# A change to a kernel

A Trainium2 kernel in Tile. Each change is traced through the code before it is run; then its result is given, and at the end why.

## The inputs

From the reference program:

~~~python
D_MODEL = 2048
BATCH = 1
SEQ = 512
DEPTH = 1
HEAD_DIM = 64
RWKV_WIDTH = 3 * D_MODEL // 8
POOL_WIDTH = D_MODEL // 4
SB_WIDTH = D_MODEL - RWKV_WIDTH - POOL_WIDTH
D_MIX = RWKV_WIDTH + POOL_WIDTH + SB_WIDTH
RWKV_HEADS = RWKV_WIDTH // HEAD_DIM
SB_HEADS = SB_WIDTH // HEAD_DIM
DECAY_RANK = 64
ICLR_RANK = 64
POOL_WINDOWS = (2, 4, 8, 16)
POOL_GROUPS = len(POOL_WINDOWS)
POOL_GROUP_WIDTH = POOL_WIDTH // POOL_GROUPS
SB_BLOCK = 128
RMS_EPS = 1e-6
GN_EPS = 64e-5
A_COLS = 4 * RWKV_WIDTH + DECAY_RANK + ICLR_RANK
B_COLS = 2 * POOL_WIDTH
C_COLS = 4 * SB_WIDTH
IN_COLS = A_COLS + B_COLS + C_COLS
_first_inputs = first_inputs
_narrow_inputs = first_inputs
DEPTH_2 = 2
CHUNK = 64
N_LEFT_CHUNKS = 8
BAND = (N_LEFT_CHUNKS + 1) * CHUNK
A_HEADS = 16
A_HEAD_DIM = 64
A_WIDTH = A_HEADS * A_HEAD_DIM
MAX_REL = 128
N_REL = 2 * MAX_REL + 1
S5_WIDTH = D_MODEL // 2
S5_GROUP = 16
S5_GROUPS = S5_WIDTH // S5_GROUP
S5_STATE = 64
DT_MIN = 0.001
DT_MAX = 0.1
EPS = 1e-6
def setup_inputs(seed=0):
    out = dict(first_inputs(seed))
    for name, value in second_inputs(seed + 1).items():
        if name != "x":
            out[name + "_2"] = value
    return out
def setup_inputs(seed=0):
    import zlib
    import numpy as np
    out = dict(_drawn_inputs(seed))
    spreads = {}
    factors = {'k_k': 7.946,
     'norm_even_g_2': 8.0,
     'w_in_even_2': 8.0,
     'rel_bias_2': 8.0,
     's5_lambda_re_2': 64.0,
     's5_lambda_im_2': 64.0,
     's5_log_dt_2': 64.0,
     's5_b_re_2': 64.0,
     's5_b_im_2': 64.0,
     's5_c_re_2': 64.0,
     's5_c_im_2': 64.0,
     's5_d_2': 8.0,
     'w_glu_2': 8.0,
     'b_glu_2': 30.462,
     'w_out_even_2': 8.0,
     'norm_odd_g_2': 8.0,
     'w_in_odd_2': 8.0,
     'b_forget_2': 8.0,
     'w_out_odd_2': 8.0}
    for name, (base, spread) in spreads.items():
        noise = np.random.default_rng([zlib.crc32(name.encode()), seed]).standard_normal(out[name].shape)
        drawn = base * np.exp(spread * noise) if base else spread * noise
        out[name] = __import__('jax').numpy.asarray(drawn.astype(out[name].dtype))
    for name, factor in factors.items():
        out[name] = (out[name] * factor).astype(out[name].dtype)
    return out
~~~

## The kernel

This version passes the check below. Parts that the changes do not touch are left out, as marked.

~~~python
import math
from contextlib import ExitStack
from collections import deque
from itertools import chain
import concourse.bass as bass
import concourse.tile as tile
from concourse import mybir
F32 = mybir.dt.float32
F32R = mybir.dt.float32r
I32 = mybir.dt.int32
BF16 = mybir.dt.bfloat16
AF = mybir.ActivationFunctionType
OP = mybir.AluOpType
PSUM = bass.MemoryType.PSUM
T = 512
KT = 16
QOFF = (512, 1024, 640, 0)
KOFF = (0, 512, 1024, 896)
BANK = ((0, 512), (512, 512), (1024, 256))
FIRST = (24,6,0)
POOL_AT = (5,5,11,11)
CHUNK = 4
RING = 4
SPLIT_AT = 1
# ... lines 25 to 31 stand in the diff
ODD_STEPS = ((4,20),16)
LAST_STEPS = ((4,16),14)
S5_STEPS = (0,10,6,16,0)
GRAM_WAIT = 2
FIRST_STEPS = 8
POOL_STEPS = 14
X_AFTER = (0,2,4,7)
NORM_AHEAD = 4
X_PRIORITY = 50
X_RING = 2
# ... lines 42 to 86 left out
def weights():
# ... lines 88 to 93 left out
    def out(name):
        first = [x for k in (0, 8) for c in (0, 1) for x in unit(name, c, k + 8, k)]
        if name == "w_out_odd_2":
            return first + units(name, *range(2, KT))
        return first + units(name, *range(2, KT - 2)) + [(name, c, k) for k in range(0, KT, CHUNK) for c in (KT - 2, KT - 1)]
# ... lines 99 to 116 left out
class Kern:
    def __init__(self, ctx, tc, A, out, dbg=None):
# ... lines 119 to 124 left out
        self.weights, self.loaded, self.parts = deque(self.plan), deque(), deque()
# ... lines 126 to 129 left out
        self.const = ctx.enter_context(tc.tile_pool(name="const", bufs=1))
        self.hl = ctx.enter_context(tc.tile_pool(name="hl", bufs=16))
        self.w = ctx.enter_context(tc.tile_pool(name="w", bufs=2))
        self.ps = ctx.enter_context(tc.tile_pool(name="ps", bufs=2, space=PSUM))
# ... lines 134 to 138 left out
    def add(self, out, a, b, eng=None):
# ... lines 140 to 142 left out
    def act(self, out, x, f, bias=None, scale=1.0):
        if bias is None:
            self.nc.scalar.activation(out, x, f, scale=scale)
        else:
            self.nc.scalar.activation(out, x, f, bias=bias, scale=scale)
    def copy(self, out, x, scale=1.0):
        self.nc.scalar.activation(out, x, AF.Copy, scale=scale)
    def split(self, hi, lo, x):
        self.copy(hi, x)
        self.sub(lo, x, hi.bitcast(F32))
# ... lines 153 to 155 left out
    def constants(self, tmp):
        nc, c = self.nc, self.const
        jp = tmp.tile([128, 128], I32, name="jp")
# ... lines 159 to 170 left out
        for h in (0, 1):
            r = slice(64 * h, 64 * h + 64)
            nc.vector.tensor_scalar(self.mk2[r, 0], jp[r, r], 0.0, None, op0=OP.is_ge)
            nc.vector.tensor_scalar(self.mk2[r, 1], jp[r, r], 0.0, -1.0 if h == 0 else 1.0, op0=OP.is_gt, op1=OP.mult)
        blk = tmp.tile([128, 128], F32, name="blk")
        nc.vector.memset(blk, 0.0)
        for h in (0, 1):
            nc.vector.memset(blk[64 * h:64 * h + 64, 64 * h:64 * h + 64], 1.0)
        mr = lambda name: c.tile([128, 128], F32R, name=name)
        self.blk_r = mr("blk_r")
        self.copy(self.blk_r, blk)
# ... lines 182 to 191 stand in the diff
        self.copy(self.ones_r, self.one.to_broadcast([128, 128]))
        self.suf_r = c.tile([128, 128], F32R, name="suf_r")
        nc.vector.tensor_scalar(self.suf_r, jp, 0.0, None, op0=OP.is_lt)
        self.omu = c.tile([128, 25], F32, name="omu")
        o, w = _PV["mu_a"]
        nc.vector.tensor_scalar(self.omu, self.pvt[:, o:o + w], -1.0, 1.0, op0=OP.mult, op1=OP.add)
        o, w = _PV["k_a"]
        self.oka = c.tile([128, 6], F32, name="oka")
        nc.vector.tensor_scalar(self.oka, self.pvt[:, o:o + w], -0.5, 1.0, op0=OP.mult, op1=OP.add)
# ... lines 201 to 214 left out
    def load_w(self, offset=200):
        if self.weights:
            name, c, k = at = self.weights.popleft()
            wr = self.w.tile([128, CHUNK, 128], F32, name="wr", bufs=RING)
            with self.tc.high_priority(offset=offset):
                self.nc.sync.dma_start(wr, self.A[name][c][:, k:k + CHUNK, :])
            self.loaded.append((at, wr))
    def split_w(self):
        if self.loaded:
# ... lines 224 to 231 left out
            else:
                self.split(wh, wl, wr)
            self.parts.append((at, wh, wl))
            self.load_w()
    def dense(self, name, c, acts, ps, k0=0, k1=None):
# ... lines 237 to 242 left out
        for k in range(k0, k1 or n):
# ... lines 244 to 246 left out
            if i == 0:
                if not self.parts:
                    self.split_w()
                w, wh, wl = self.parts.popleft()
                self.used += 1
                assert w == (name, c, k), (w, name, c, k)
            if i == SPLIT_AT:
                while len(self.parts) < self.lead and self.loaded:
                    self.split_w()
            hi, lo = acts[k]
            nc.tensor.matmul(ps, wh[:, i], hi, start=(k == 0), stop=False)
            nc.tensor.matmul(ps, wh[:, i], lo, start=False, stop=False)
            nc.tensor.matmul(ps, wl[:, i], hi, start=False, stop=(k == n - 1))
            yield
    def forget(self, w, acts, ps):
        for k, a in enumerate(acts):
            for i, x in enumerate(a):
                self.nc.tensor.matmul(ps[0:48], w[:, k], x, start=(k + i == 0), stop=(k == KT - 1 and i == 1))
            yield
    def dense_halves(self, name, units, acts, ps):
# ... lines 267 to 269 left out
        for s in (slice(0, T // 2), slice(T // 2, T)):
            for c, p in zip(units, ps):
                for k in range(n):
                    i = k % CHUNK
                    if not s.start:
                        if i == 0:
                            if not self.parts:
                                self.split_w()
                            w[c, k] = self.parts.popleft()[1:]
                        if i == SPLIT_AT:
                            while self.loaded and len(self.parts) < RING - 1:
                                self.split_w()
                    wh, wl = w[c, k - i]
                    hi, lo = acts[k]
                    nc.tensor.matmul(p[:, s], wh[:, i], hi[:, s], start=(k == 0), stop=False)
                    nc.tensor.matmul(p[:, s], wh[:, i], lo[:, s], start=False, stop=False)
                    nc.tensor.matmul(p[:, s], wl[:, i], hi[:, s], start=False, stop=(k == n - 1))
                    yield
    def pump(self, n):
        for _ in range(n):
# ... lines 290 to 294 left out
                next(self.extra, None)
    def big(self):
        return self.ps.tile([128, 512], F32, name="big", bufs=2)
    def early(self):
        return self.ps.tile([128, 512], F32, name="pa", bufs=2)
    def small(self):
        return self.ps.tile([128, 512], F32, name="sm", bufs=4)
    def ring(self, pool, name, bufs):
        return lambda dt=F32: pool.tile([128, T], dt, name=name, bufs=bufs)
# ... lines 304 to 335 stand in the diff
    def newton(self, m, y, t):
        V = self.nc.vector
        V.tensor_scalar(y, m.bitcast(I32), -0.5, 1597463007.0, op0=OP.mult, op1=OP.add)
        y = y.bitcast(F32)
        for _ in range(3):
            self.mul(t, y, y)
            V.scalar_tensor_tensor(t, t, -0.5, m, op0=OP.mult, op1=OP.mult)
            V.scalar_tensor_tensor(y, t, 1.5, y, op0=OP.add, op1=OP.mult)
        return y
    def sums(self, ps, hi, lo, mat):
        self.nc.tensor.matmul(ps, mat, hi, start=True, stop=False)
        self.nc.tensor.matmul(ps, mat, lo, start=False, stop=True)
        return ps
    def sumsq(self, pool, ssq, o, x, ring=None):
# ... lines 350 to 352 left out
        sq = ring() if ring else pool.tile([128, T], F32, name="sq", bufs=2)
        self.act(sq, x, AF.Square)
        if o < KT - 1:
            self.add(ssq, ssq, sq, eng=self.nc.gpsimd)
        return sq
    def out_operands(self, pool, yd):
        acts, tiles = [], []
        def load(k, n=KT - 1):
            while len(acts) < min(k + 1, n):
                while len(acts) + len(tiles) < min(k + 3, KT - 1):
                    tiles.append(pool.tile([128, T], F32, name="yl"))
                    self.nc.sync.dma_start(tiles[-1], yd[len(acts) + len(tiles) - 1])
                acts.append(self.operand(tiles.pop(0)))
# ... lines 366 to 369 left out
        ps = [self.big(), self.big()]
# ... lines 371 to 384 left out
    def out_last(self, x, name):
        for _ in self.stream:
            pass
        acts, ps, main = self.out_first
        acts.append(self.operand(x))
        finish(main)
        finish(self.dense(name, 1, acts, ps[1], 8))
    def make_acts(self, xs, gain=None):
        acts = []
        for k, x in enumerate(xs):
            acts.append(self.operand(x, None if gain is None else self.pv(gain, k)))
        return acts
    def operand(self, x, gain=None, eng=None, by=lambda t: t):
        hi = self.hl.tile([128, T], F32R, name="hi")
        lo = self.hl.tile([128, T], F32R, name="lo")
        if gain is None:
            self.split(by(hi), by(lo), x)
            return hi, lo
        if eng is None:
            self.copy(hi, x, scale=gain)
        else:
            eng.tensor_scalar(hi, x, gain, None, op0=OP.mult)
        self.nc.vector.scalar_tensor_tensor(lo, x, gain, hi.bitcast(F32), op0=OP.mult, op1=OP.subtract)
        return hi, lo
    def token_rs(self, pool, sums, n=4, lag=4):
        nc = self.nc
        V = nc.vector
        ps = self.early()
        for b in range(n):
            for i, s in enumerate(sums):
                nc.tensor.matmul(ps[:, b:b + 1], s[:, 128 * b:128 * b + 128], self.one, start=(i == 0),
                                 stop=(i == len(sums) - 1))
        small = lambda dt=F32: pool.tile([128, n], dt, name="nr", bufs=4)
        yield
        m = small()
        V.tensor_scalar(m, ps[:, 0:n], 1.0 / 2048, 1e-6, op0=OP.mult, op1=OP.add)
        y = self.newton(m, small(I32), small())
        for _ in range(lag):
            yield
        ps = self.early()
        for b in range(n):
            self.spread(ps[:, 128 * b:128 * b + 128], y[:, b:b + 1].to_broadcast([128, 128]))
        rs = self.const.tile([128, T], F32, name="rs", bufs=2)
        self.copy(rs[:, 0:128 * n], ps[:, 0:128 * n])
        return rs, ps
    def first(self, main, side, wait):
        out = []
        def steps():
            out.append((yield from side))
        finish(beside(main, steps(), wait))
        return out[0]
    def block1(self):
        nc, tc, A = self.nc, self.tc, self.A
        V = nc.vector
        self.pvt = self.const.tile([128, _nv], F32, name="pvt")
        yd = self.dram.tile([KT, 128, T], F32, name="y1")
        fr = ExitStack()
        self.fr = fr.enter_context(tc.tile_pool(name="fr", bufs=2))
        with tc.tile_pool(name="rk", bufs=1) as rp:
            acts = []
            tm = self.ring(rp, "tm", 9)
            xs = [self.fr.tile([128, 8, 3, 64], F32, name="RKV") for _ in range(2)]
            xs.append(rp.tile([128, 2, 8, 3, 64], F32, name="GT").rearrange("p a c x t -> p (a c) x t"))
            xs += [self.fr.tile([128, 8, 2, 64], F32, name="BK") for _ in range(2)]
# ... lines 449 to 451 left out
            ps = [self.small() for _ in FIRST]
# ... lines 453 to 459 left out
            def norm():
                sq = None
                for o in range(KT):
                    sq = self.sumsq(rp, ssq, o, xs[o], tm)
                    for _ in range(SQUARE_RATE):
                        yield
                self.add(ssq, ssq, sq)
                return (yield from self.token_rs(rp, [ssq], lag=RS_LAG_1))
            def main():
# ... lines 469 to 471 left out
                for i in range(n * KT):
# ... lines 473 to 475 left out
                    while len(acts) < min(KT, CHUNK * (j // (n * CHUNK)) + min(CHUNK, j % (n * CHUNK) + 1)):
                        acts.append(self.operand(xs[len(acts)], self.pv("norm_g", len(acts))))
# ... lines 478 to 482 left out
            with tc.manual_schedule(engines={nc.sync.engine}):
                nc.sync.dma_start(self.pvt, A["pv"])
                load(X_FIRST)
                with tc.tile_pool(name="tmp", bufs=1) as tmp:
                    self.constants(tmp)
                rs, _ = self.first(main(), norm(), SQUARE_WAIT)
            self.where = 0
            self.pre = {("w_in", c): t for c, t in zip(FIRST, ps)}
            self.rwkv(rp, tm, yd, acts, rs)
        with ExitStack() as st:
            fr = st.enter_context(fr)
            yl = st.enter_context(tc.tile_pool(name="yl", bufs=4))
            par = st.enter_context(tc.tile_pool(name="par", bufs=1))
            with tc.tile_pool(name="sb", bufs=2) as sp:
                tm = self.ring(sp, "tm", 8)
# ... lines 498 to 504 left out
    def out_proj(self, yl, yd, W, xold, gain, name, after, prep=False):
        nc, A = self.nc, self.A
        xd = self.dram.tile([KT, 128, T], F32, name=name)
        with ExitStack() as st:
# ... lines 509 to 515 left out
            if forget:
# ... lines 517 to 519 left out
                for i in (0, 16):
                    self.copy(wf[:, :, i:i + 16], w)
# ... lines 522 to 524 left out
            for o in range(KT):
                while len(xts) < 2 and o + len(xts) < KT:
                    xts.append(op.tile([128, T], F32, name="xr", bufs=X_RING))
                    with self.tc.high_priority(offset=X_PRIORITY):
                        self.nc.sync.dma_start(xts[-1], xold[o + len(xts) - 1])
                if not pss and o < KT - 2:
                    pss.append(self.big())
                    for _ in self.dense(W, o, acts, pss[0]):
                        next(steps, None)
                elif not pss:
                    pss = [self.big(), self.big()]
                    for k in range(0, KT, CHUNK):
                        for i in (0, 1):
                            for n, _ in enumerate(self.dense(W, o + i, acts, pss[i], k, k + CHUNK)):
                                next(steps, None)
                                n = k + n - 1
                                if i and 0 <= n < KT - 2:
                                    new.append(self.operand(xs[n], self.pv(gain, n)))
# ... lines 543 to 545 left out
                xs.append(xn)
# ... lines 547 to 549 left out
                sq = self.sumsq(op, ssq, o, xn)
                if o >= KT - 2:
                    new.append(self.operand(xn, self.pv(gain, o)))
# ... lines 553 to 555 left out
            for at, ps in zip(after, (self.small(), self.big())):
                main.append(self.forget(wf, new, ps) if at[0] == "w_forget_2" else self.dense(*at, new, ps))
                self.pre[at] = ps
            self.add(ssq, ssq, sq)
            rs, _ = self.first(chain(*main), self.token_rs(op, [ssq], lag=RS_LAG), RS_WAIT[forget])
        return xd, new, rs
    def softmax(self, pool, S, bias, n0):
        nc = self.nc
        V = nc.vector
# ... lines 565 to 567 left out
        for b in range(4):
            t, o, n = S[b]
            V.tensor_tensor_reduce(Pm[:, QOFF[b]:QOFF[b] + n], t[:, o:o + n], bias(b), 1.0, -3e38, OP.add, OP.max,
                                   mx[:, b:b + 1])
        V.tensor_scalar(mx, mx, -1.0, None, op0=OP.mult)
        for b in range(4):
            n = 128 * b + 128
            d = Pm[:, QOFF[b]:QOFF[b] + n]
            nc.scalar.activation(d, d, AF.Exp, bias=mx[:, b:b + 1], accum_out=sm[:, b:b + 1])
# ... lines 577 to 583 left out
    def parts_of(self, ring, x):
        hi, lo = ring(F32R), ring(F32R)
        self.split(hi, lo, x)
        return hi, lo
# ... lines 588 to 592 left out
    def turn(self, Pm, PT, lo=None):
        nc = self.nc
        ps = [self.small() for _ in range(3)]
# ... lines 596 to 600 left out
        for (o, n), t in zip(BANK, ps):
            self.copy(PT[:, o:o + n], t[:, 0:n])
            if lo is not None:
                self.sub(lo[:, o:o + n], t[:, 0:n], PT[:, o:o + n].bitcast(F32))
    def stacked_q(self, pool, q):
        out = []
        for p in (0, 1):
            h, o = slice(64 * p, 64 * p + 64), slice(64 - 64 * p, 128 - 64 * p)
            t = pool.tile([128, T], F32R, name="q2", bufs=2)
            self.copy(t[h], q[h])
            self.sub(t[o], q[h], t[h].bitcast(F32))
            out.append(t)
        return out
    def second_parts(self, pool):
        self.kl = [pool.tile([128, T], F32R, name="kl%d" % p, bufs=1) for p in (0, 1)]
        for p, t in enumerate(self.kl):
            self.nc.gpsimd.memset(t[64 - 64 * p:128 - 64 * p].bitcast(F32), 0.0)
    def stacked_k(self, pool, k):
        out = []
        for p, lo in enumerate(self.kl):
            h, o = slice(64 * p, 64 * p + 64), slice(64 - 64 * p, 128 - 64 * p)
            t = pool.tile([128, T], F32R, name="k2", bufs=2)
            self.copy(t[h], k[h])
            self.sub(lo[h], k[h], t[h].bitcast(F32))
            self.copy(t[o], k[h])
            out.append((t, lo))
        return out
    def scores(self, out, p, a, b, q2, k2, flip):
        for i, k in enumerate(k2[p]):
# ... lines 630 to 632 left out
    def qblocks(self):
        z = [self.small() for _ in range(3)]
        return [(z[QOFF[b] // 512], QOFF[b] % 512, 128 * b + 128) for b in range(4)]
    def even(self, xd, acts, rs):
        nc, tc, A = self.nc, self.tc, self.A
        V = nc.vector
        W = "w_in_even_2"
        yd = self.dram.tile([KT, 128, T], F32, name="y2")
        with tc.tile_pool(name="yl", bufs=4) as yl:
            with tc.tile_pool(name="ys", bufs=8) as ysp:
                ys = []
                with tc.tile_pool(name="ye", bufs=16) as yp:
                    y = []
                    with tc.tile_pool(name="s5", bufs=2) as ep:
# ... lines 647 to 672 left out
                    with tc.tile_pool(name="ev", bufs=2) as ep:
# ... lines 674 to 676 left out
                        def front(j):
# ... lines 678 to 681 left out
                            tb = []
                            for p in (0, 1):
                                tb.append(ep.tile([128, 512], F32, name="tb", bufs=4))
# ... lines 685 to 711 left out
                        for j in range(8):
                            q, k, v, tb = ready.pop(j)
# ... lines 714 to 766 left out
    def s5_params(self, keep, pool):
        nc, A = self.nc, self.A
        V = nc.vector
# ... lines 770 to 816 left out
        self.act(cn, ang, AF.Sin, scale=0.5)
        for _ in range(4):
# ... lines 819 to 857 left out
        sq = [(self.s5er, self.s5ei)]
# ... lines 859 to 862 left out
        for i in range(8):
            gs = slice(4 * i, 4 * i + 4)
            fr, fi = (pool.tile([128, 4, 128], F32, name=x, bufs=1) for x in ("fr", "fi"))
# ... lines 866 to 878 left out
    def s5_prep(self, pool):
        nc, A = self.nc, self.A
        V = nc.vector
# ... lines 882 to 921 left out
        for f in range(4):
            gs = slice(8 * f, 8 * f + 8)
            wide = lambda t: t[:, gs, None].to_broadcast([128, 8, 16])
            Br, Bi, Cn = (pool.tile([128, 8, 16], F32, name="s5b", bufs=6) for _ in range(3))
            yield from self.cmul(Br, Bi, wide(cr), wide(ci), bc[:, 0, gs], bc[:, 1, gs], tmw)
            Cr, Ci = bc[:, 2, gs], bc[:, 3, gs]
            V.tensor_scalar(Cn, Ci, -1.0, None, op0=OP.mult)
            AB = yield from expand((3, 2, 1, 0), Br, Bi, False, wide)
            for _ in range(POOL_STEPS):
                yield
            g = self.small()
# ... lines 933 to 938 left out
            V.tensor_tensor(kt, wide(dsk), md[:, None, :].to_broadcast([128, 8, 16]), op=OP.mult)
# ... lines 940 to 944 left out
            for i in (0, 1):
                for q in range(2):
                    g = self.small()
# ... lines 948 to 951 left out
                    self.copy(w, g)
                    yield
                    self.nc.sync.dma_start(self.s5w[2 * f + q, :, i, :], w)
            CA = yield from expand((1, 2, 3, 4), Cr, Ci, True, wide)
# ... lines 956 to 964 left out
    def s5_tile(self, ep, U, k3, ysp, i, ys):
        nc = self.nc
        V = nc.vector
        P = nc.gpsimd
        gs = slice(4 * i, 4 * i + 4)
# ... lines 970 to 976 left out
        for a in (0, 1):
            h = slice(64 * a, 64 * a + 64)
            self.copy(k3[h, :, a].rearrange("p q (c t) -> p q t c", t=4), kr[h].rearrange("p q (t c) -> p q t c", t=4))
        fr, fi = (ph[:, x].rearrange("p (g m) -> p g m", g=4) for x in (0, 1))
        rh = ep.tile([128, 4, 128], F32, name="rh", bufs=1)
        self.copy(rh, self.s5rho[:, gs, None].to_broadcast([128, 4, 128]))
        P.memset(rh[:, :, 0:1], 0.0)
        self.pump(S5_STEPS[0 if i else 1])
        wr, wi = self.small(), self.small()
# ... lines 986 to 989 left out
        tm = lambda: ep.tile([128, 512], F32, name="s5", bufs=7)
        zr, zi, a, b = (tm() for _ in range(4))
        self.mul(zr, wr, f(fr))
        self.mul(a, wi, f(fi))
        self.mul(zi, wi, f(fr))
# ... lines 995 to 1001 left out
        for p, q, op in ((zr, zi, OP.subtract), (zi, zr, OP.add)):
# ... lines 1003 to 1006 left out
            self.mul(c, p, fr[:, :, 0:127])
            self.mul(d, q, fi[:, :, 0:127])
            self.tt(x[:, :, 1:128], c, d, op, P)
            X.append(x)
        self.pump(S5_STEPS[3])
        g = self.small()
# ... lines 1013 to 1024 left out
        ys.append(y)
    def odd(self, xd, acts, rs):
        nc, tc, A = self.nc, self.tc, self.A
        V = nc.vector
        W = "w_in_odd_2"
        yd = self.dram.tile([KT, 128, T], F32, name="y3")
        yl = self.ctx.enter_context(tc.tile_pool(name="yl", bufs=4))
        with tc.tile_pool(name="od", bufs=2) as ep:
                tm, qk = self.ring(ep, "tm", 3), self.ring(ep, "qk", 4)
                gr = self.ring(ep, "gate", 3)
                ps = self.pre.pop(("w_forget_2", 0))
                f = tm()
                self.copy(f[0:16], ps[32:48])
# ... lines 1038 to 1045 left out
                self.act(l, l, AF.Exp, scale=-1.0)
                self.act(l, l, AF.Ln, bias=1.0)
                V.scalar_tensor_tensor(f, f, 0.0, l, op0=OP.min, op1=OP.subtract)
                cum = ep.tile([16, T], F32, name="cum", bufs=1)
                on = ep.tile([16, T], F32, name="on", bufs=1)
# ... lines 1051 to 1059 left out
                def columns():
                    ps = self.small()
# ... lines 1062 to 1066 left out
                def front(h):
                    q = yield from self.projected(tm, h, acts, rs, W, scale=1.0 / math.sqrt(128))
# ... lines 1069 to 1082 left out
                def gate(h, v):
                    vt = []
                    def turn():
                        vt.append(self.token_major(ep, v, parts=True))
                        yield
                    z = yield from beside(self.projected(gr, 48 + h, acts, rs, W, scale=0.5), turn(), 2)
# ... lines 1089 to 1092 left out
                for h in range(16):
# ... lines 1094 to 1101 left out
                    P = self.softmax(ep, S, lambda b: D[:, QOFF[b]:QOFF[b] + 128 * b + 128], wait[0][0])
# ... lines 1103 to 1107 left out
                    o = self.small()
# ... lines 1109 to 1120 left out
        with tc.tile_pool(name="fin", bufs=3) as op:
# ... lines 1122 to 1125 left out
            for o in range(KT - 2):
# ... lines 1127 to 1136 left out
                self.copy(xn, xn, scale=self.pv("final_norm_g_2", o))
            units = KT - 2, KT - 1
            xts = []
            for o in units:
                xts.append(op.tile([128, T], F32, name="xr"))
# ... lines 1142 to 1147 left out
            def add(i, s):
                xn = x[:, units[i], s]
                self.add(xn, ps[i][:, s], xts[i][:, s])
                sq = op.tile([128, T], F32, name="sq", bufs=2)[:, s]
                self.act(sq, xn, AF.Square)
                if i == 0:
                    self.add(ssq[:, s], ssq[:, s], sq, eng=nc.gpsimd)
                self.copy(xn, xn, scale=self.pv("final_norm_g_2", units[i]))
                return sq
            def scale(s, r, every, *groups):
# ... lines 1158 to 1165 left out
            a, b = slice(0, T // 2), slice(T // 2, T)
# ... lines 1167 to 1169 left out
            sq = add(1, a)
            steps(FINAL_STEPS)
            rs = self.first((steps(1) for _ in range(KT - FINAL_STEPS)), self.token_rs(op, [ssq[:, a], sq], 2, FINAL_LAG), 0)
            add(0, b)
            for _ in scale(a, rs, 2, *((o, o + 4) for o in range(0, KT, 4))):
                steps(4)
            finish(main)
            sq = add(1, b)
            rs = finish(self.token_rs(op, [ssq[:, b], sq], 2, 0))
            finish(scale(b, rs, 4, (0, 2), (2, 6), (6, 10), (10, 14), (14, 16)))
    def shifted(self, ring, c, acts, rs, out=None, scale=None):
        nc = self.nc
        t = yield from self.projected(ring, c, acts, rs, scale=scale)
        if out is None:
            out = ring()
        self.copy(out, t, scale=self.omu[:, c:c + 1])
# ... lines 1186 to 1188 left out
    def projected(self, ring, c, acts, rs, w="w_in", scale=None, order=None):
        ps = self.pre.pop((w, c), None)
# ... lines 1191 to 1193 left out
        t = ring()
# ... lines 1195 to 1197 left out
        elif scale is None:
            self.mul(t, ps, rs)
        else:
            self.nc.vector.scalar_tensor_tensor(t, ps, scale, rs, op0=OP.mult, op1=OP.mult)
        return t
    def rwkv(self, pool, tm, yd, acts, rs):
        nc = self.nc
        V = nc.vector
# ... lines 1206 to 1209 left out
        tb = self.ring(pool, "tb", 4)
        ready = {}
        def front(j):
            RKV = self.fr.tile([128, 8, 3, 64], F32, name="RKV")
            BK = self.fr.tile([128, 8, 2, 64], F32, name="BK")
            up = pool.tile([128, 128], F32, name="up", bufs=2)
            self.nc.sync.dma_start(up, self.A["upA"][:, 128 * j:128 * j + 128])
            k = yield from self.shifted(tm, 6 + j, acts, rs)
            kk, sq, Pi, P, b = (tm() for _ in range(5))
            self.copy(kk, k, scale=self.pv("k_k", j))
            self.act(sq, kk, AF.Square)
            PT = pool.tile([128, 8], F32, name="PT", bufs=2)
            ks = []
            def decay():
                both = self.early(), self.early()
                for i, ps in enumerate(both):
                    h = slice(64 * i, 64 * i + 64)
                    nc.tensor.matmul(ps, up[h], wdad[h], start=True, stop=True)
                for t, ps, bias in zip((Pi, b), both, ("w0", "a0")):
                    self.act(t, ps, AF.Tanh, bias=self.half[bias][:, j:j + 1], scale=0.5)
                V.tensor_scalar(Pi, Pi, 0.5, 0.5, op0=OP.mult, op1=OP.add)
                V.tensor_tensor_scan(P, self.reset.rearrange("p c t -> p (c t)"), Pi, 0.0, OP.mult, OP.add)
                self.act(Pi, P, AF.Exp, scale=C05)
                self.act(P, P, AF.Exp, scale=-C05)
                yield
                def use(_, y):
# ... lines 1236 to 1242 stand in the diff
                self.mul(k2, k2, k)
                V.scalar_tensor_tensor(b, b, 1.0, kk, op0=OP.add, op1=OP.mult)
                V.scalar_tensor_tensor(BK[:, :, 0, :], ch(b), 0.5, ch(Pi), op0=OP.mult, op1=OP.mult)
                self.mul(BK[:, :, 1, :], ch(k2), ch(Pi))
                ks.append(k2)
            gate = yield from beside(self.shifted(tm, 18 + j, acts, rs,
                                                  out=pool.tile([128, T], F32, name="gate", bufs=2), scale=0.5),
                                     decay(), RWKV_WAIT[0])
# ... lines 1251 to 1253 left out
            def bonus():
# ... lines 1255 to 1263 left out
                hi, lo = tm(F32R), tm(F32R)
                self.split(hi, lo, bo)
                for _ in range(4):
                    yield
                self.copy(bon, self.sums(self.early(), hi, lo, self.blk_r))
            vt = yield from beside(self.shifted(tm, 12 + j, acts, rs), bonus(), 0)
            self.copy(RKV[:, :, 2, :], ch(vt))
            self.mul(bon, bon, vt)
            ready[j] = RKV, BK, PT, bon, gate
        def norm(j, g, bon, gate):
            hi, lo = tb(F32R), tb(F32R)
            self.split(hi, lo, g)
            for _ in range(3):
                yield
            gc = self.sums(self.small(), hi, lo, self.cen_r)
            yc, sq = tb(), tb()
            self.copy(yc, gc)
            self.act(sq, yc, AF.Square)
            def use(_, y):
                self.mul(yc, yc, y)
                self.act(yc, yc, AF.Identity, bias=self.pv("gn_b", j), scale=self.pv("gn_g", j))
                self.add(bon, bon, yc)
                self.mul(bon, bon, gate)
# ... lines 1287 to 1294 stand in the diff
            self.stream = chain(*self.pools(j, pool, tm, yd, acts, rs),
                                front(j + 1) if j < 5 else self.stick_front(tm, 0, acts, rs))
            RKV, BK, PT, bon, gate = ready.pop(j)
            if j:
                pump(GRAM_WAIT)
            GT = pool.tile([128, 2, 8, 3, 64], F32, name="GT")
            for c0 in (0, 4):
                gs = self.small(), self.small()
                for c in range(4):
                    for p, g in enumerate(gs):
                        h = slice(64 * p, 64 * p + 64)
                        nc.tensor.matmul(g[:, 128 * c:128 * c + 128], BK[h, c0 + c, :, :],
                                         RKV[h, c0 + c, 0:2, :], start=True, stop=True)
                for p, g in enumerate(gs):
                    V.tensor_tensor(GT[:, p, c0:c0 + 4, 0:3:2, :],
                                    g.rearrange("p (c a t) -> p c a t", c=4, a=2),
                                    self.mk2[:, None, :, :].to_broadcast([128, 4, 2, 64]), op=OP.mult)
# ... lines 1312 to 1315 left out
            KM = []
            for c0 in (0, 4):
                g = self.small()
                for c in range(4):
                    nc.tensor.transpose(g[:, 128 * c:128 * c + 128], BK[:, c0 + c, :, :], self.ident)
                for p in (0, 1):
                    self.copy(GT[:, p, c0:c0 + 4, 1, :],
                              g.rearrange("p (c a t) -> p c a t", c=4, a=2)[:, :, p, :])
                pump(RWKV_STEPS[1])
                g = self.small()
# ... lines 1326 to 1328 left out
                self.copy(UV[64:128, c0:c0 + 4, :, :], g[64:128])
                KM.append(pool.tile([64, 4, 2, 2, 64], F32, name="KM", bufs=2))
                self.copy(KM[-1][:, :, :, 0, :], g[0:64])
                pump(RWKV_STEPS[1])
            pump(RWKV_STEPS[10])
            for c0 in (0, 4):
                g = self.small()
# ... lines 1336 to 1339 left out
                for p in (0, 1):
                    self.copy(KM[c0 // 4][:, :, p, 1, :], g[64 * p:64 * p + 64, 0:256].rearrange("p (c t) -> p c t", c=4))
# ... lines 1342 to 1346 left out
            for c0 in (0, 4):
                Wn.append(pool.tile([64, 2, 4, 64], F32, name="Wn", bufs=2))
                g = self.small()
# ... lines 1350 to 1354 left out
                for p in (0, 1):
                    h = slice(64 * p, 64 * p + 64)
                    self.copy(Wn[-1][:, p], gv[h, :, 0, :])
                    self.copy(UV[0:64, c0:c0 + 4, p, :], gv[h, :, 1, :])
                pump(RWKV_STEPS[5] if c0 else 0)
            for c0 in (0, 4):
                g = self.small()
# ... lines 1362 to 1367 left out
                self.add(QE[:, c0:c0 + 4, 1, :], gv[:, :, 1, :],
                         self.id2[:, None, :].to_broadcast([128, 4, 64]))
                pump(RWKV_STEPS[6] if c0 else 0)
            Fs = pool.tile([128, 8, 64], F32, name="Fs")
            g = self.small()
# ... lines 1373 to 1376 left out
            V.tensor_tensor(Fs, g.rearrange("p (c t) -> p c t", c=8), PT[:, :, None].to_broadcast([128, 8, 64]),
# ... lines 1378 to 1380 left out
            for c in range(1, 7):
                g = self.small()
                for p in (0, 1):
                    h = slice(64 * p, 64 * p + 64)
# ... lines 1385 to 1387 left out
                S.append(st)
                pump(RWKV_STEPS[8])
            g = self.small()
# ... lines 1391 to 1394 left out
            for c in range(1, 8):
                for p in (0, 1):
                    h = slice(64 * p, 64 * p + 64)
# ... lines 1398 to 1408 left out
    def invert(self, pool, GT):
        nc = self.nc
        V = nc.vector
# ... lines 1412 to 1414 left out
        for q in (0, 1):
            h = slice(32 * q, 32 * q + 32)
# ... lines 1417 to 1422 left out
        for j in range(1, 15):
# ... lines 1424 to 1426 left out
            self.mul(tv, X[:, j + 1:16, j:j + 1].to_broadcast([64, n, j]),
                     X[:, j:j + 1, 0:j].to_broadcast([64, n, j]), G)
            self.add(X[:, j + 1:16, 0:j], X[:, j + 1:16, 0:j], tv, G)
        return X
    def inverse(self, pool, GT, X):
        nc = self.nc
        V = nc.vector
        XE = pool.tile([64, 16, 32], F32, name="xa", bufs=2)
        XF = pool.tile([64, 2, 16, 16], F32, name="xa", bufs=2)
        for e in (0, 1):
            m = self.m16[0:64, e:e + 1]
            self.copy(XE[:, :, 16 * e:16 * e + 16], X, scale=m)
            self.copy(XF[:, e], X, scale=m)
# ... lines 1440 to 1447 left out
        half = ((0, slice(0, 32)), (32, slice(32, 64)))
        g = self.small()
# ... lines 1450 to 1456 left out
        self.copy(T1, g3(g), scale=self.m16[0:64, 1:2])
        self.pump(INVERSE_STEPS[2])
        g = self.small()
# ... lines 1460 to 1471 left out
        g = self.small()
# ... lines 1473 to 1476 left out
        self.copy(T1[32:64], g3(g)[32:64])
        self.pump(RWKV_STEPS[4])
        g = self.small()
# ... lines 1480 to 1483 left out
        self.copy(XT[0:32, :, 0:32], XC[0:32], scale=-1.0)
        self.copy(XT[32:64, :, 32:64], XC[32:64], scale=-1.0)
        self.copy(XT[0:32, :, 32:64], g3(g)[0:32], scale=-1.0)
# ... lines 1487 to 1490 left out
    def pool_mix(self, pool, tm, yd, acts, rs, g):
        nc = self.nc
        pw = pool.tile([128, 128], F32, name="pw", bufs=1)
# ... lines 1494 to 1497 left out
        while n < win:
            s2 = tm()
            self.add(s2[:, n:T], s[:, n:T], s[:, 0:T - n])
            self.copy(s2[:, 0:n], s[:, 0:n])
# ... lines 1502 to 1507 left out
        gate = yield from self.projected(tm, 29 + g, acts, rs, scale=0.5)
        self.silu(gate, tm(), gate)
        ps = self.early()
        nc.tensor.matmul(ps, pw, d, start=True, stop=True)
        nc.vector.scalar_tensor_tensor(gate, ps, self.pv("pool_scale", g), gate, op0=OP.mult, op1=OP.mult)
        self.nc.sync.dma_start(yd[POOL_TILE[g]], gate)
    def token_major(self, pool, t, parts=False):
        ps = self.early()
# ... lines 1516 to 1518 left out
        vt = pool.tile([128, 4, 128], F32R if parts else F32, name="vt", bufs=2)
        self.copy(f(vt), ps)
        if not parts:
            return vt
        lo = pool.tile([128, 4, 128], F32R, name="vl", bufs=2)
        self.sub(f(lo), ps, f(vt).bitcast(F32))
        return vt, lo
    def stick_front(self, tm, j, acts, rs, pool=None):
        nc = self.nc
        V = nc.vector
        RKV = self.fr.tile([128, 8, 3, 64], F32, name="RKV").rearrange("p c x t -> p (c x t)")
        BK = self.fr.tile([128, 8, 2, 64], F32, name="BK").rearrange("p c x t -> p (c x t)")
        q, k, gate, vt = (t[:, o:o + T] for t, o in ((RKV, 0), (RKV, T), (RKV, 2 * T), (BK, 0)))
        x = []
        for out, c, gain in ((q, 33 + j, self.qg8), (k, 39 + j, self.pv("kn_g"))):
            t = yield from self.projected(tm, c, acts, rs)
            sq = tm()
            self.act(sq, t, AF.Square)
            x.append((out, t, gain, sq))
        def use(i, y):
            out, t, gain, _ = x[i]
            V.scalar_tensor_tensor(out, t, gain, y, op0=OP.mult, op1=OP.mult)
            if pool:
                two.append((self.stacked_k if i else self.stacked_q)(pool, out))
# ... lines 1543 to 1550 stand in the diff
                nc.tensor.transpose(ps[:, 128 * b:128 * b + 128], v[:, 128 * b:128 * b + 128], self.ident)
            self.copy(vt, ps)
            yield
        yield from beside(self.projected(lambda: gate, 51 + j, acts, rs, scale=0.5), turn(), STICK_WAIT[1])
        self.silu(gate, tm(), gate)
        self.ready[j] = *(two or (q, k)), vt.rearrange("p (b c) -> p b c", b=4), gate
    def causal(self, t):
        d = t.rearrange("p (b n) -> p b n", n=256)[:, 0::2, 0:128]
        self.mul(d, d, self.m_lt[:, None, :].to_broadcast([128, 3, 128]))
        self.mul(t[:, 896:1024], t[:, 896:1024], self.m_lt)
    def stick(self, pool, tm, yd, acts, rs, yl):
        nc = self.nc
        V = nc.vector
        OFF = KOFF
        def values(j, vt, W, gate):
            o = self.small()
            for b in range(4):
                n = 512 - 128 * b
                for p in (0, 1):
                    h = slice(64 * p, 64 * p + 64)
# ... lines 1571 to 1577 left out
        for j in range(6):
# ... lines 1579 to 1585 left out
            sums = []
            self.where = 2 if j else 1
            for p in (0, 1):
                z = [self.small() for _ in range(3)]
                at = lambda b: (z[OFF[b] // 512], OFF[b] % 512)
                for b in (0, 1, 3, 2):
                    t, o = at(b)
                    self.scores(t[:, o:o + 512 - 128 * b], p, slice(128 * b, 512), slice(128 * b, 128 * b + 128), q, k,
# ... lines 1594 to 1596 left out
                for (o, n), t in zip(BANK, z):
                    self.act(L[:, o:o + n], t[:, 0:n], AF.Abs)
                self.act(L, L, AF.Exp, scale=-1.0)
                self.act(L, L, AF.Ln, bias=1.0)
                self.pump(STICK_STEPS[p][0])
                for (o, n), t in zip(BANK, z):
# ... lines 1603 to 1606 left out
                hi = pool.tile([128, 1280], F32R, name="sbh", bufs=2)
                lo = pool.tile([128, 1280], F32R, name="sbo", bufs=2)
                self.split(hi, lo, N)
                sums.append((E, hi, lo))
# ... lines 1611 to 1613 left out
            for p, (E, hi, lo) in enumerate(sums):
                s = [self.small() for _ in range(3)]
                for b in (0, 1, 3, 2):
                    t, o = s[OFF[b] // 512], OFF[b] % 512
                    mm = []
                    for b2 in range(b, 4):
                        n = 512 - 128 * b2
                        for x in (hi, lo):
                            mm.append((t[:, o + 128 * (b2 - b):o + 128 * (b2 - b) + n],
                                       self.suf_r if b2 == b else self.ones_r, x[:, OFF[b2]:OFF[b2] + n]))
                    for i, (o_, l_, r_) in enumerate(mm):
                        nc.tensor.matmul(o_, l_, r_, start=(i == 0), stop=(i == len(mm) - 1))
                for (o, n), t in zip(BANK, s):
                    self.sub(E[:, o:o + n], E[:, o:o + n], t[:, 0:n])
                self.act(E, E, AF.Exp)
# ... lines 1629 to 1631 left out
            last = j, vt, [E for E, _, _ in sums], gate
# ... lines 1633 to 1649 left out
def prep(inputs):
# ... lines 1651 to 1653 left out
    tiles = lambda w: np.ascontiguousarray(
        w.reshape(w.shape[0] // 128, 128, w.shape[1] // 128, 128).transpose(2, 1, 0, 3))
    pv = []
    for n in _PV:
# ... lines 1658 to 1660 left out
        pv.append(cols(v))
# ... lines 1662 to 1664 left out
    at = [(RW_AT + POOL_TILE + SB_AT).index(k) for k in range(KT)]
# ... lines 1666 to 1677 left out
    at = np.arange(128)[:, None] + 384 - np.arange(512)[None, :]
    A["tb"] = r[:, np.clip(at, -128, 128) + 128]
# ... lines 1680 to 1704 left out
~~~

## The check

Each version is built for the chip and then run in the instruction-level simulator with its race detector on. The run must end, and the outputs must be finite and agree with the reference within bounds. A version can fail by a data race, a semaphore race, a deadlock, NaN or inf, wrong values, a read of memory that it has not written, or a refusal by the build. The simulator fills memory that was never written with NaN and refuses most reads of bytes that still belong to an earlier tile. Tile gives a tile its slot at its first write; tiles of one tag take their slots in the order in which the code first writes them, while other ready work may be reordered; a deadlock over slots is found when the kernel is built. The race detector takes semaphore waits and drains, with what follows from them, as order. Queue order serves between TensorE's matmuls and transposes, except in the row-tile case below; on another engine it does not order a compute instruction's write after an earlier compute instruction's read, whatever the distance. It also counts as data races, when nothing orders them, two engines on one PSUM bank and 32-partition quadrant, reads included; two matmuls from different row tiles of one tiling mode into one bank and quadrant; and two Pool instructions in which different Q7 cores both read or both write the same 16 partitions, the cores being counted from each operand's start partition. A wait on an engine's compute instruction covers its earlier compute instructions. Most reads of SBUF or PSUM bytes last written under another tensor's name are refused, padding included.

## Change 1, to the kernel above

~~~diff
--- before.py
+++ after.py
@@ -25,7 +25,7 @@
 EXTRA_RATE = (.4,.5,.5,.5)
 RWKV_WAIT = (5,(2,2,4))
 STICK_WAIT = (8,6)
-HEAD_LAG = (3,5,7)
+HEAD_LAG = (0,4,0)
 RWKV_STEPS = (0,0,0,(13,6),4,4,3,3,3,1,1)
 STICK_STEPS = ((7,7),(9,7),(4,8),(4,11))
 EVEN_STEPS = ((3,8),(6,8),10)
@@ -182,10 +182,14 @@
         self.cen_r = mr("cen_r")
         V = nc.vector
         V.scalar_tensor_tensor(self.cen_r, blk, -1.0 / 64, self.ident, op0=OP.mult, op1=OP.add)
-        self.heads = c.tile([128, 2], F32, name="heads")
-        V.tensor_copy(self.heads, blk[:, 0:128:64])
+        self.mean_r = mr("mean_r")
+        self.copy(self.mean_r, blk, scale=1.0 / 64)
         self.ident_r = mr("ident_r")
         self.copy(self.ident_r, self.ident)
+        self.floors = {}
+        for f in (1e-6, 64e-5):
+            self.floors[f] = c.tile([128, 1], F32, name="floor")
+            V.memset(self.floors[f], f)
         self.one = c.tile([128, 1], F32, name="one")
         nc.vector.memset(self.one, 1.0)
         self.ones_r = mr("ones_r")
@@ -304,32 +308,31 @@
     def silu(self, g, t, half):
         self.act(t, half, AF.Tanh)
         self.nc.vector.scalar_tensor_tensor(g, t, 1.0, half, op0=OP.add, op1=OP.mult)
-    def head_rs(self, pool, ring, sqs, ops, use, lag=4):
-        nc = self.nc
-        V = nc.vector
-        n = 8 * len(sqs)
-        ps = self.early()
-        for i, sq in enumerate(sqs):
-            for b in range(4):
-                nc.tensor.matmul(ps[:, 8 * i + 2 * b:8 * i + 2 * b + 2], sq[:, 128 * b:128 * b + 128], self.heads,
-                                 start=True, stop=True)
-        small = lambda name, dt=F32: pool.tile([128, n], dt, name=name, bufs=2)
-        m = small("hm")
-        ops(m, ps[:, 0:n])
-        y = self.newton(m, small("hy", I32), small("ht"))
-        wide = []
-        for i in range(len(sqs)):
-            wide.append(ring())
-            V.tensor_copy(wide[i].rearrange("p (g c) -> p g c", c=64),
-                          y[:, 8 * i:8 * i + 8, None].to_broadcast([128, 8, 64]))
+    def head_rs(self, ring, sqs, mat, op, floor, use, lag):
+        V = self.nc.vector
+        parts = []
+        for sq in sqs:
+            parts.append((ring(F32R), ring(F32R)))
+            self.split(*parts[-1], sq)
         for _ in range(lag):
             yield
-        for i, t in enumerate(wide):
-            ps = self.early()
-            for b in range(4):
-                n = slice(128 * b, 128 * b + 128)
-                self.spread(ps[:, n], t[:, n])
-            use(i, ps)
+        first = []
+        for sq, (hi, lo) in zip(sqs, parts):
+            ps = self.sums(self.early(), hi, lo, mat)
+            y, t = sq, ring()
+            if op == OP.add:
+                self.act(y, ps, AF.Ln, bias=self.floors[floor])
+            else:
+                V.tensor_scalar(y, ps, floor, None, op0=op)
+                self.act(y, y, AF.Ln)
+            first.append((ps, y, t))
+        for _, y, _ in first:
+            self.act(y, y, AF.Exp, scale=-0.5)
+        for i, (ps, y, t) in enumerate(first):
+            V.scalar_tensor_tensor(t, y, -0.5, y, op0=OP.mult, op1=OP.mult)
+            V.scalar_tensor_tensor(t, ps, floor, t, op0=op, op1=OP.mult)
+            V.scalar_tensor_tensor(y, t, 1.5, y, op0=OP.add, op1=OP.mult)
+            use(i, y)
             yield
     def spread(self, out, y):
         self.nc.tensor.transpose(out, y, self.ident)
@@ -1236,7 +1239,7 @@
                     self.mul(kk, kk, y)
                     self.mul(RKV[:, :, 1, 1:64], ch(kk)[:, :, 1:64], ch(P)[:, :, 0:63])
                     V.tensor_copy(RKV[:, :, 1, 0:1], ch(kk)[:, :, 0:1])
-                yield from self.head_rs(pool, tm, [sq], lambda m, s: V.tensor_scalar(m, s, 1e-24, None, op0=OP.max), use, HEAD_LAG[0])
+                yield from self.head_rs(tm, [sq], self.blk_r, OP.max, 1e-24, use, HEAD_LAG[0])
                 V.tensor_copy(PT, ch(P)[:, :, 63])
                 k2 = tm()
                 self.act(k2, b, AF.Identity, bias=self.oka[:, j:j + 1], scale=self.half["k_a"][:, j:j + 1])
@@ -1287,8 +1290,7 @@
                 self.nc.sync.dma_start(yd[j], bon)
             for _ in range(3):
                 yield
-            yield from self.head_rs(pool, tb, [sq], lambda m, s: V.tensor_scalar(m, s, 1.0 / 64, 64e-5, op0=OP.mult,
-                                                                            op1=OP.add), use, HEAD_LAG[1])
+            yield from self.head_rs(tb, [sq], self.mean_r, OP.add, 64e-5, use, HEAD_LAG[1])
         finish(front(0))
         pump = self.pump
         for j in range(6):
@@ -1543,8 +1545,7 @@
         two = []
         v = yield from beside(
             self.projected(tm, 45 + j, acts, rs),
-            self.head_rs(self.fr, tm, [y for _, _, _, y in x],
-                         lambda m, s: V.tensor_scalar(m, s, 1.0 / 64, 1e-6, op0=OP.mult, op1=OP.add), use, HEAD_LAG[2]), STICK_WAIT[0])
+            self.head_rs(tm, [y for _, _, _, y in x], self.mean_r, OP.add, 1e-6, use, HEAD_LAG[2]), STICK_WAIT[0])
         def turn():
             ps = self.early()
             for b in range(4):
~~~

### Trace

1. The diff, hunk by hunk.
 - `HEAD_LAG` goes from (3,5,7) to (0,4,0): the yields between the parts and the sums.
 - `constants`: `heads` [128,2] goes; `mean_r` [128,128] F32R comes in pool `const`. A loop makes two [128,1] tiles, both `name="floor"`, in `const`, each with a Vector memset.
 - `head_rs`: the pool argument and the `hm`, `hy`, `ht` tiles go. New are F32R parts from the caller's ring, one [128,512] bank of tag `pa` per square, ScalarE Ln and Exp, and one Newton step on Vector.
 - Three call sites: `decay` (ring `tm`, `blk_r`, max, 1e-24), `norm` (ring `tb`, `mean_r`, add, 64e-5), and `stick_front` (ring `tm`, `mean_r`, add, 1e-6).

2. `self.copy(self.mean_r, blk, scale=1.0 / 64)`. `blk` is memset to 0.0 in full and its diagonal blocks to 1.0 before this. 1/64 is a power of two, so the value is exact in any split format. A [128,128] mean matrix as the stationary operand gives each of the 128 output partitions the mean of its own head's 64 channels, for 512 tokens. The output is 512 fp32, exactly one bank. `blk_r` for the key norm gives the sum. Both match the old sums, with the 1/64 moved into the matrix. Legal, and closed.

3. Arithmetic of `head_rs`. With m = ps + floor, y0 = exp(-0.5 ln m). Then t = -0.5·y0², t = (ps op floor)·t = -0.5·m·y0², and y = (t + 1.5)·y0. That is one Newton step for m^-1/2, and it repairs the table error of Exp and Ln. For the max branch, `V.tensor_scalar(y, ps, floor, None, op0=op)` writes max(ps, 1e-24), a normal fp32. The STT uses the same max. Each Vector instruction takes one PSUM input at most. `use(i, y)` now gets an SBUF tile already laid out by channel and token, which is what `self.mul(kk, kk, y)` and `self.mul(yc, yc, y)` need. Values close.

4. Does `y = sq` overwrite a live input? `split` reads `sq` into hi and lo, then Ln writes `sq` after the matmuls on hi and lo. Tile tracks this write after read. The caller does not use `sq` again: `x[i]` unpacks it as `_`. Closed.

5. Does the ring run dry? In `stick_front` the live `tm` tiles are two t, two sq and four parts: 8, against 9 slots in `rwkv` and 8 in `stick`. The two new `t = ring()` tiles take slots only at their first write, in the last loop, after every `sums`. The parts have no reader after their matmuls, so four slots come free without needing t. The tile of the projected v can likewise take one of them. In `norm`, `tb` has 4: the first hi and lo free after `gc`, then yc and sq plus two parts make 4, and t takes a part's slot. In `decay`, k, kk, sq, Pi, P, b and two parts make 8 of 9, apart from the gate's projection, and the parts again come free. No cycle is visible here.

6. PSUM tag `pa`, bufs=2. `stick_front` asks for two banks in the `first` loop, and both stay until the last loop reads `ps`. `use` for i=0 with `stacked_q` asks for no `pa`. The interleaved dense projection takes its bank from tag `big`, not from `pa`. Closed as far as printed lines reach.

7. The floors. `self.floors[f] = c.tile([128, 1], F32, name="floor")` runs twice, and `c` is `tc.tile_pool(name="const", bufs=1)`. Do the two share a slot? In this code the name is the tag: `pool.tile([128, n], dt, name="nr", bufs=4)` gives several tiles from one ring, `rs` in `const` passes `bufs=2` explicitly to keep two, and `kl%d` builds distinct names with `bufs=1`. The floor calls pass neither a tag nor bufs. Hence one slot holds both.
 - Trip 1, f=1e-6: tile F1, memset takes slot 0.
 - Trip 2, f=64e-5: tile F2, memset needs slot 0, so it waits for F1's release.

8. When is F1 released? After all its accessors. They are `self.act(y, ps, AF.Ln, bias=self.floors[floor])` in every `stick_front`, traced long after the memset of F2; j=0 first appears in the stream of `rwkv` j=5, the others later. F2 is read by the same line from `norm` of each rwkv pair.

9. Can F1's reads run ahead, so that F2's memset merely comes late? For that, the Ln of `stick_front` must not depend on `norm`. `norm(0)`'s Ln reads its `self.early()` bank with F2 as bias, and cannot run before F2's memset. So that `pa` bank stays held. Tag `pa` has two banks, first written in code order; later `norm` calls each take one and hold it likewise, and `stick_front`'s sums come behind them in the same ring. With `norm(0)` and `norm(1)` stuck, both banks are taken.
 - Chain: F2 memset waits for F1's release; that waits for the `stick_front` Ln; that waits for its `pa` bank; that waits for `norm`'s Ln and its later read of `ps`; those wait for the F2 memset. A closed cycle, on every order the scheduler may pick.

10. Could the second tile instead overwrite the first, giving a wrong epsilon or a stale read? The slot is handed over only on release, and the scheduler allocates from the free pool, so the wait comes first and the stale read is never reached.

11. Weighing. The arithmetic, layouts and rings close. The two same-named constants in a single-slot pool form a cycle independent of timing, so the forecast is a deadlock over slots found when the kernel is built.

Verdict before the run: it deadlocks (chance of passing: 4 in 100).

### Result

The version deadlocked.

~~~text
DeadlockException: Deadlock detected!
Tile floor_135 (needed by I-136, InstMemset from kernel.py::192) is waiting for a slot of tag 'floor' (without tag= or offset=, a tile's tag is its name) of pool 'const' (bufs=1); all of that tag's slots are held by floor_133.
Tile wr_194 (needed by I-195, InstDMACopy from kernel.py::224) is waiting for a slot of tag 'wr' (without tag= or offset=, a tile's tag is its name) of pool 'w' (bufs=4); all of that tag's slots are held by wr_100, wr_180, wr_92, wr_96.
Tile up_1556 (needed by I-1557, InstDMACopy from kernel.py::1219) is waiting for a slot of tag 'up' (without tag= or offset=, a tile's tag is its name) of pool 'rk' (bufs=2); all of that tag's slots are held by up_555, up_809.
Tile pw_5175 (needed by I-5176, InstDMACopy from kernel.py::1496) is waiting for a slot of tag 'pw' (without tag= or offset=, a tile's tag is its name) of pool 'rk' (bufs=1); all of that tag's slots are held by pw_4742.
If the tiles on a line above must be live at the same time, raise bufs= for their tag or give some of them another tag.
  line 1701, in kernel: with tile.TileContext(nc) as tc, ExitStack() as ctx:
~~~

## Trying a fix

Steps 7 to 9 found this fault. The memset of `floor_135`, at line 192, is the second trip's, for 64e-5; `floor_133` is the 1e-6 tile, holding the only slot of tag `floor` in `const` (bufs=1). A repair can supply one slot for each floor, since both live through the kernel.

~~~diff
--- before.py
+++ after.py
@@ -189,5 +189,5 @@
         self.floors = {}
         for f in (1e-6, 64e-5):
-            self.floors[f] = c.tile([128, 1], F32, name="floor")
+            self.floors[f] = c.tile([128, 1], F32, name="floor", bufs=2)
             V.memset(self.floors[f], f)
         self.one = c.tile([128, 1], F32, name="one")
~~~

With `bufs=2` each floor owns a slot for the whole kernel, so neither memset waits; the form matches `rs` in the same pool. The extra space is one padded [128, 1] slot, while `heads` and the `hm`, `hy`, `ht` tiles are gone. The risks left are a second deadlock over `tm`, `tb` or `pa` that the first one hid, and the accuracy of a single Newton step on a sum near 1e-24. The printed lines close on both. Chance of passing: 77 in 100.

The patched version passed the check.

The run confirms that a second `floor` slot lets the kernel build and pass; nothing was run on a chip. The patch cures the fault and gives up nothing of the change. The text before the patch says "both live through the kernel", but the printed readers are only in `norm` and `stick_front`; both floors must still live together. The forecast's "The printed lines close on both" is too strong: the use of `tm`, `tb` and `pa` rests partly on left-out lines.

## Why change 1 failed

The rule comes from the message: without `tag=` or `offset=`, a tile's tag is its name, so a loop under one fixed name that passes no `bufs=` of its own shares the pool's `bufs`. A slot passes on only after its tile's last access, here a read. Before the change, the constants printed in `constants` had a name each, and the epsilons were immediates that took no slot. The `wr`, `up` and `pw` lines are likely consequences. up_555, likely the tile of `front(0)`, is still held, so the stall likely set in before any `norm`.

On a chip. The build stops while the instructions are being ordered, so no program exists and nothing reaches a chip.

The trace in hindsight. The trace forecast the deadlock rightly, and steps 7 and 8 decided it. Step 9 is false in "With `norm(0)` and `norm(1)` stuck, both banks are taken". `norm(0)`'s `t` is never written, and the `tb` tiles of `norm(1)` come after it in first-write order, so `norm(1)` does not reach its bank. The cycle survives because the `pa` tile of `norm(1)` still precedes that of `stick_front`. The held up_555 also suggests a stall earlier than the one step 9 describes. Step 6 rests partly on left-out lines; the pass of the patched version settles the doubts of steps 3 to 6 for the check.

To carry over. When a change creates several tiles under one name or tag, in a loop or not, count those that must be live together, compare the count with that tag's `bufs`, and find the last reader of the first before trusting the write that needs its slot.
